# A change to a kernel

A Trainium2 kernel in raw Bass. Each change is traced through the code before it is run; then its result is given, and at the end why.

## The inputs

From the reference program:

~~~python
D_MODEL = 1024
BATCH = 1
SEQ = 512
DEPTH = 1
HEAD_DIM = 64
N_HEADS = 8
N_KV_HEADS = 2
GROUP = N_HEADS // N_KV_HEADS
WINDOW = 128
BLOCK = 128
ATTN_SCALE = HEAD_DIM ** -0.5
ATTN_WIDTH = N_HEADS * HEAD_DIM
KV_WIDTH = N_KV_HEADS * HEAD_DIM
CONV_GROUPS = 8
CONV_WIDTH = CONV_GROUPS * 64
CONV_K = 3
IN_WIDTH = ATTN_WIDTH + 2 * KV_WIDTH + 3 * CONV_WIDTH + 2 * D_MODEL
D_FF = 2816
FFN_CONV_K = 3
NORM_EPS = 1e-5
DEPTH_2 = 2
CHUNK = 64
MIX_WIDTH = D_MODEL
ATT_HEADS = 8
ATT_HEAD_DIM = 64
ATT_WIDTH = ATT_HEADS * ATT_HEAD_DIM
LEFT_CHUNKS = 8
BAND = (LEFT_CHUNKS + 1) * CHUNK
REL_CLIP = 256
RET_HEADS = 4
RET_HEAD_DIM = 128
RET_WIDTH = RET_HEADS * RET_HEAD_DIM
SPLIT_WIDTHS = (ATT_WIDTH, ATT_WIDTH, ATT_WIDTH, ATT_WIDTH,
                RET_WIDTH, RET_WIDTH, RET_WIDTH, RET_WIDTH)
IN_WIDTH_2 = sum(SPLIT_WIDTHS)
EPS = 1e-6
ROPE_BASE = 10000.0
NEG_INF = -1e30
_drawn_inputs = setup_inputs
def setup_inputs(seed=0):
    out = dict(first_inputs(seed))
    for name, value in second_inputs(seed + 1).items():
        if name != "x":
            out[name + "_2"] = value
    return out
def setup_inputs(seed=0):
    import zlib
    import numpy as np
    out = dict(_drawn_inputs(seed))
    spreads = {}
    factors = {'sinks': 7.599, 'ffn_norm': 2.922, 'rel_bias_2': 8.0, 'final_gain_2': 2.867}
    for name, (base, spread) in spreads.items():
        noise = np.random.default_rng([zlib.crc32(name.encode()), seed]).standard_normal(out[name].shape)
        drawn = base * np.exp(spread * noise) if base else spread * noise
        out[name] = __import__('jax').numpy.asarray(drawn.astype(out[name].dtype))
    for name, factor in factors.items():
        out[name] = (out[name] * factor).astype(out[name].dtype)
    return out
~~~

## The kernel

This version passes the check below. Parts that the changes do not touch are left out, as marked.

~~~python
from contextlib import ExitStack
import numpy as np
import concourse.bass as bass
from concourse import mybir
ACT = mybir.ActivationFunctionType
ALU = mybir.AluOpType
F32 = mybir.dt.float32
F32R = mybir.dt.float32r
I32 = mybir.dt.int32
AX = mybir.AxisListType
MASKED = -1e30
WARM = 10
ROUND = float(1.5 * 2 ** 23)
WH, WL, Z = 0, 3072, 6144
# ... lines 15 to 21 left out
AV, RVH, RVL = Z + 8192, Z + 12288, Z + 14336
YRH, YRL = AV, AV + 2048
QK = Z + 16384
K2P = Z + 20480
P2H, P2L = Z + 22528, Z + 24192
# ... lines 27 to 52 left out
PARTS = [list(range(0, 8)), list(range(8, 16)), list(range(16, 22))]
# ... lines 54 to 129 left out
class Queues:
# ... lines 131 to 134 left out
    def put(self, engine, name, after, fn, sem=None, step=1):
        if name is not None:
# ... lines 137 to 149 left out
    def T(self, name, after, fn):
        self.put("tensor", name, after, fn)
    def dma(self, name, after, out, src, sem, engine="sync"):
        self.put(engine, name, after, lambda e: e.dma_start(out, src), sem=sem, step=16)
    def emit(self, engine, e, sems):
        waited = {}
        for name, waits, fn, sem, step in self.q[engine]:
# ... lines 157 to 161 left out
            if name is not None:
                inst.then_inc(sems[sem], step)
def two_blocks_kernel(nc, w_units, consts, dmat, x, x_rows, pvec, positions, rel, gain, out, stop=None):
# ... lines 165 to 170 left out
    with ctx:
        RA = ctx.enter_context(nc.sbuf_tensor("RA", [128, R_COLS], F32R))
# ... lines 173 to 179 left out
        Q = Queues()
        A, V, G, T, dma = Q.A, Q.V, Q.G, Q.T, Q.dma
        def R(c, n=512, p0=0, p1=128):
            return RA[p0:p1, c:c + n]
# ... lines 184 to 191 left out
        def steps(ap, dims):
            return bass.AP(ap.tensor, ap.offset, [list(ap.ap[0])] + dims)
        def bank(b, n=512, c=0, p0=0, p1=128):
            return PS[b][p0:p1, c:c + n]
# ... lines 196 to 203 left out
        def func(dst, src, f, scale=1.0, bias=0.0, accum=None):
            if accum is None:
# ... lines 206 to 217 left out
        def ts(dst, src, s1, op0, s2=None, op1=None):
            if s2 is None:
# ... lines 220 to 223 left out
        def mmul(dst, a, b, start, stop_):
            return lambda e: e.matmul(dst, a, b, start=start, stop=stop_)
        freed, held = {}, set()
        def take(x):
            assert x not in held, x
            held.add(x)
            return freed.pop(x, [])
        def free(x, *names):
            held.discard(x)
            freed[x] = list(names)
        def in_step(chains):
            chains = [c for c in chains if c is not None]
            while chains:
                chains = [c for c in chains if next(c, 0) is None]
        def staggered(chains):
            chains = list(chains)
# ... lines 240 to 267 left out
        def prepare_to(u):
            while prepared[0] <= min(u, NU - 1):
# ... lines 270 to 273 left out
                wait = [f"raw.{v}"]
                if 3 <= v < f3:
                    wait.append(f"gemm.{keys[v - 3]}")
                if v == f3:
                    wait.append("gemm.1g7")
                if v == f3 + 4:
                    wait.append("1s.10.1")
                A(f"wh.{v}", wait, copy(R(h, n), F(RAW + 1024 * (v % 3), n)))
# ... lines 282 to 288 left out
        def mm3(o, sh, sl, mh, ml, start, stop_, after=(), name=None):
            T(None, after, mmul(o, sh, mh, start, False))
            T(None, [], mmul(o, sh, ml, False, False))
            T(name, [], mmul(o, sl, mh, False, stop_))
        def gemm_tall(key, b, xh, xl, nk=8, xafter=None, lead=2):
            u = unit(key, lead)
            h, l = w_slot[u]
            for k in range(nk):
                after = [f"wl.{u}"] + take(f"bank{b}") if k == 0 else []
                if xafter is not None:
                    after = after + xafter(k)
                mm3(bank(b), R(h + 128 * k, 128), R(l + 128 * k, 128), R(xh(k)), R(xl(k)),
# ... lines 301 to 303 left out
        def gemm_pair(keys_, banks, xh, xl, nk=8, xafter=None):
            us = [unit(keys_[0]), index[keys_[1]]]
            for k in range(nk):
                for key, u, b in zip(keys_, us, banks):
                    h, l = w_slot[u]
                    after = [f"wl.{u}"] + take(f"bank{b}") if k == 0 else []
                    if xafter is not None:
                        after = after + xafter(k)
                    mm3(bank(b), R(h + 128 * k, 128), R(l + 128 * k, 128), R(xh(k)), R(xl(k)),
                        k == 0, k == nk - 1, after, f"gemm.{key}" if k == nk - 1 else None)
                at_half()
        def gemm_wide(key, ks, banks, xh, xl, first, last, xafter):
            u = unit(key)
            h, l = w_slot[u]
            for i, k in enumerate(ks):
                for m, b in enumerate(banks):
# ... lines 320 to 325 left out
                    fin = i == 1 and m == len(banks) - 1
                    mm3(bank(b), R(h + c, 128), R(l + c, 128), R(xh(k)), R(xl(k)),
                        first and i == 0, last and i == 1, after, f"gemm.{key}" if fin else None)
                if i == 0:
                    at_half()
        def gemm_first(key, banks, xh, xl):
            h, l = w_slot[0]
            for i in range(2):
                halves = ((h, xh, [f"xh.{i}", f"wh.0.{i}"]), (h, xl, [f"xl.{i}"]), (l, xh, [f"wl.0.{i}"]))
                for n, (w, xop, after) in enumerate(halves):
                    for m, b in enumerate(banks):
                        fin = f"gemm.{key}" if i == 1 and n == 2 and m == 3 else None
                        T(fin, after if m == 0 else [], mmul(bank(b), R(w + 512 * i + 128 * m, 128), R(xop(i)),
                                                             i == 0 and n == 0, False))
        def token_major(key, ks, places, colw, first, last, xafter=None, high=XH, low=XL):
# ... lines 341 to 343 left out
            for i, k in enumerate(ks):
                for t in range(4):
# ... lines 346 to 349 left out
                    if xafter is not None:
# ... lines 351 to 353 left out
                    fin = f"gemm.{key}" if n == 4 * len(ks) - 1 else None
                    o = bank(b, colw, c)
                    mh, ml = R(hw + colw * i, colw), R(lw + colw * i, colw)
                    sh, sl = R(high + 512 * k + 128 * t, 128), R(low + 512 * k + 128 * t, 128)
                    T(None, after, mmul(o, sh, mh, st, False))
                    T(None, [], mmul(o, sh, ml, False, False))
                    T(fin, [], mmul(o, sl, mh, False, sp))
# ... lines 361 to 373 left out
        def turn_squares(tag, src, b, after):
            for t in range(4):
                T(f"{tag}.sT" if t == 3 else None, after + ["ident"] + take(f"bank{b}") if t == 0 else [],
# ... lines 377 to 381 left out
        def col_rstd(tag, ms, dst, tmp, after, n=4, rows=None):
# ... lines 383 to 386 left out
            V(tag, [f"{tag}.u"], stt(F(dst, n) if rows is None else rows, F(tmp, n), 1.5, F(dst, n), ALU.add, ALU.mult))
        def bit_rstd(tag, ss, ms, dst, tmp, after, scale, eps, E=G):
            if ss is not None:
# ... lines 390 to 396 left out
            for n in range(3):
                last = tag if n == 2 else f"{tag}.y{n}"
                E(f"{tag}.t{n}", [prev], mul(t, F(ms, 4), y))
                if E is V:
# ... lines 401 to 420 left out
        def spread(tag, col, b, after):
            for t in range(4):
                T(tag if t == 3 else None, after + ["ident"] + take(f"bank{b}") if t == 0 else [],
# ... lines 424 to 478 left out
        for n in range(WARM):
            T(None, ["z1a"] if n == 0 else [], mmul(bank(7), R(K2A, 128), R(K2A), True, True))
# ... lines 481 to 507 left out
        def stacked_q(key, b, qa, qb, after, bias=None, scale=1.0, src=None):
            of = (lambda p: bank(b, 512, 0, p, p + 64)) if src is None else (lambda p: F(src[0], 512, p, p + 64))
            for n, (q, p) in enumerate(((qa, 0), (qb, 64))):
                f = ACT.Copy if bias is None else ACT.Identity
                bb = 0.0 if bias is None else F(bias, 1, p, p + 64)
                A(f"{key}.h{n}", after, func(R(q, 512, p, p + 64), of(p), f, scale=scale, bias=bb))
            yield
            for n, (q, p) in enumerate(((qa, 0), (qb, 64))):
                dst, hi = R(q, 512, 64 - p, 128 - p), Rf(q, 512, p, p + 64)
                if bias is None:
# ... lines 518 to 520 left out
                V(f"{key}.l{n}", [f"{key}.h1" if src is None else f"{key}.h{n}"], fn)
            free(f"bank{b}" if src is None else src[1], f"{key}.l1")
        def stacked_k(key, b, k1a, k1b, k2a, k2b, after, zeroed, bias=None, src=None):
            of = (lambda p: bank(b, 512, 0, p, p + 64)) if src is None else (lambda p: F(src[0], 512, p, p + 64))
            for n, (k1, p, d) in enumerate(((k1a, 0, 0), (k1b, 64, 64), (k1a, 0, 64), (k1b, 64, 0))):
                f = ACT.Copy if bias is None else ACT.Identity
                bb = 0.0 if bias is None else F(bias, 1, p, p + 64)
                A(f"{key}.h{n}", after, func(R(k1, 512, d, d + 64), of(p), f, bias=bb))
            yield
            for n, (k1, k2, p) in enumerate(((k1a, k2a, 0), (k1b, k2b, 64))):
                dst, hi = R(k2, 512, p, p + 64), Rf(k1, 512, p, p + 64)
                if bias is None:
# ... lines 533 to 535 left out
                V(f"{key}.l{n}", [f"{key}.h3" if src is None else f"{key}.h{n}", zeroed], fn)
            free(f"bank{b}" if src is None else src[1], f"{key}.l1", f"{key}.h3")
        def stacked_scores(o, q, k1, k2, i, k0, nk, after, name):
            T(None, after, mmul(o, R(q + 128 * i, 128), R(k1 + k0, nk), True, False))
            T(name, [], mmul(o, R(q + 128 * i, 128), R(k2 + k0, nk), False, True))
# ... lines 541 to 661 left out
        def a_transpose(s):
            n, g = stages[s]
            pr = PR + 1024 * (s % 2)
            for j in range(2 if n else 1):
                b = 6 + j
                for t in range(4):
                    after = [f"pm.{s}", "identr"] + take(f"bank{b}") if t == 0 else []
                    T(f"pT.{s}.{j}" if t == 3 else None, after,
# ... lines 670 to 680 left out
        def a_values(s):
            n, g = stages[s]
            nb = 2 if n else 1
            for j in range(nb):
                kb = n - nb + 1 + j
                after = [f"pTl.{s}.{j}"]
                if j == 0:
                    after = after + take("bank3") + (["vl"] if s == 0 else [])
                v = R(VV + 256 * kb + 128 * g, 128)
                T(None, after, mmul(bank(3), v, R(P1H + 512 * j), j == 0, False))
                T(f"at.{s}" if j == nb - 1 else None, [], mmul(bank(3), v, R(P1L + 512 * j), False, j == nb - 1))
            for j in range(nb):
                free(f"pt1.{j}", f"at.{s}")
        def both_halves(tag, after, head, dst):
# ... lines 695 to 698 left out
            free("bank3", tag)
# ... lines 700 to 710 left out
        def a_slot(s, evacuate):
# ... lines 712 to 717 left out
            fin = a_finish(s - 3) if 0 <= s - 3 < 8 else iter(())
# ... lines 719 to 721 left out
            for c in (fin, split, fin, soft, split, evac):
                next(c, 0)
            in_step([soft, evac, fin])
        A("identr", ["ident"], copy(U(TI, 128), F(ID, 128)))
        slot = 0
        for t in range(4):
            for w in ("cc", "cx", "cb"):
# ... lines 729 to 731 left out
                if slot == 0:
                    for i in range(4):
                        T("vT" if i == 3 else None, ["vf"] + take("bank7") if i == 0 else [],
# ... lines 735 to 802 left out
        B8 = list(range(8))
# ... lines 804 to 825 left out
        for m in range(8):
# ... lines 827 to 839 left out
            for k in range(4):
                mm3(bank(ba), R(hw + 128 * k, 128), R(lw + 128 * k, 128), R(AH + 512 * k), R(AL + 512 * k),
                    k == 0, k == 3, [f"wl.{u}", "al.7"] + take(f"bank{ba}") if k == 0 else [],
                    f"br{m}.a" if k == 3 else None)
            for k in range(4):
                c = 512 + 128 * k
                mm3(bank(bc), R(hw + c, 128), R(lw + c, 128), R(CH + 512 * k), R(CL + 512 * k),
# ... lines 847 to 854 left out
        def squares(tag, m, after, acc, engine=V):
# ... lines 856 to 1006 left out
        for l in range(2):
# ... lines 1008 to 1087 left out
            def split_values(places):
                for t in places:
                    src, dh, dl = stacked_v("av", t, AV + 1024 * t, [])
                    rc = F(rcol + t, 1)
                    A(f"{pre}avh.{t}", [f"gemm.{l}v3", f"{pre}rcol"], func(dh, src, ACT.Copy, scale=rc))
                    V(f"{pre}avl.{t}", [f"{pre}avh.{t}"], stt(dl, src, rc, dh.bitcast(F32), ALU.mult, ALU.subtract))
                    free(f"bank{t}", f"{pre}avl.{t}")
# ... lines 1095 to 1149 left out
            def half_scores(h, half):
                item = h // 2 if h < 8 else h - 4
                cols = item_cols(item)
                for n, i in enumerate(((3, 0), (2, 1))[half]):
# ... lines 1154 to 1160 left out
                    else:
                        after = after + [f"{l}q{item}.l", f"{l}k{item}.l"]
                        j = 3 - i
                        mm3(bank(b, w), R(cols[2] + 128 * j, 128), R(cols[3] + 128 * j, 128),
# ... lines 1165 to 1167 left out
                    free(f"qk{item % 2}k", f"{pre}s.{h}.1")
            def half_soft(h, half):
                pair = ((3, 0), (2, 1))[half]
                for n, i in enumerate(pair):
                    b = 4 + n
                    w = 128 * (i + 1)
                    pc = PB + hoff[i]
                    if h >= 8:
                        V(f"{pre}pn.{h}.{i}", [f"{pre}s.{h}.{i}", f"{pre}D.{h}"] + take(f"pb{i}"),
                          mul(F(pc, w), bank(b, w), F(DT + 512 * (h % 2), w)))
                        free(f"bank{b}", f"{pre}pn.{h}.{i}")
                        continue
                    sc = SB + hoff[i]
                    nm = F(NM + i, 1)
                    hk = HK + 512 * (h % 2) + 127 + 128 * i
                    V(f"{pre}m.{h}.{i}", [f"{pre}s.{h}.{i}", f"{pre}hk.{h}", "fill.1"] + take(f"sb{i}"),
                      lambda e, sc=sc, w=w, b=b, hk=hk, nm=nm: e.tensor_tensor_reduce(
                          F(sc, w), bank(b, w), steps(F(hk, 1), [[-1, w]]), -1.0, 3.0e38, ALU.add, ALU.min, nm))
                    free(f"bank{b}", f"{pre}m.{h}.{i}")
                    A(f"{pre}e.{h}.{i}", [f"{pre}m.{h}.{i}"] + take(f"pb{i}"), func(
                        F(pc, w), F(sc, w), ACT.Exp, scale=-1.0, bias=nm, accum=F(DE + i, 1)))
                    free(f"sb{i}", f"{pre}e.{h}.{i}")
                yield
                if h < 8:
                    half_store(h, half)
                if half == 1:
                    last = f"{pre}pn.{h}.1" if h >= 8 else f"{pre}m.{h}.1"
                    free(f"{'hk' if h < 8 else 'dt'}{h % 2}", last)
                    if h + 2 < 12:
                        load_head(h + 2)
            def half_store(h, half):
                pair = ((3, 0), (2, 1))[half]
                V(f"{pre}vt.{h}.{half}", [f"{pre}e.{h}.{i}" for i in pair] + take("vt"), lambda e: e.transpose(
                    steps(F(VT, 1), [[32, 5], [160, 4], [1, 32]]), F(PB + 640 * half, 640).rearrange(
                        "p (t c j) -> p t c j", t=5, c=4)))
                for i in pair:
                    free(f"pb{i}", f"{pre}vt.{h}.{half}")
                for a in range(4):
                    dma(f"{pre}st.{h}.{half}" if a == 3 else f"{pre}st.{h}.{half}.{a}",
                        [f"{pre}vt.{h}.{half}"] + (take(f"turned{half}") if a == 0 else []),
                        bass.AP(turned[half].tensor, turned[half].offset + 160 * a, [[640, 32], [20480, 4], [1, 160]]),
                        steps(F(VT, 1, 32 * a, 32 * a + 32), [[160, 4], [1, 160]]), f"st{half}")
                free("vt", f"{pre}st.{h}.{half}")
                if half == 1:
                    V(f"{pre}r.{h}", [f"{pre}e.{h}.{i}" for i in range(4)] + ["fill.2"], recip(
                        steps(F(RDC, 1), [[8, 4], [1, 1]]), F(DE, 4).rearrange("p (i o) -> p i o", o=1)))
                    V(f"{pre}rt.{h}", [f"{pre}r.{h}"] + take("rdt"), lambda e: e.transpose(F(RDT, 32), F(RDC, 32)))
            def half_load(h, half):
                dma(f"{pre}ld.{h}.{half}", [f"{pre}st.{h}.{half}"] + take(f"tp{half}"),
                    TPF[0:128, 640 * half:640 * half + 640], turned[half], f"ld{half}")
                free(f"turned{half}", f"{pre}ld.{h}.{half}")
                if half == 1:
                    dma(f"{pre}rs.{h}", [f"{pre}rt.{h}"] + take(f"rows{h % 2}"),
                        rows[h % 2].rearrange("(n j) -> n j", j=32), FA[0:128:8, RDT:RDT + 32], "rs")
                    free("rdt", f"{pre}rs.{h}")
            def spread_rows(h):
                p = 64 * (h % 2)
                dma(f"{pre}rl.{h}", [f"{pre}rs.{h}", "gemm.0q0"] + (take("db") if h % 2 == 0 else []), Rf(DB, 512, p, p + 64),
                    rows[h % 2].rearrange("(o n) -> o n", o=1).to_broadcast([64, 512]), "rl")
                free(f"rows{h % 2}", f"{pre}rl.{h}")
            def half_split(h, half):
                parts = []
                for n, i in enumerate(((3, 0), (2, 1))[half]):
                    w = 128 * (i + 1)
                    if h < 8:
                        tile = (hoff[i] - 640 * half) // 128
                        src = steps(TPF[0:128, 640 * half + 32 * tile:640 * half + 32 * tile + 1],
                                    [[32, i + 1], [160, 4], [1, 32]])
                        d = lambda c, i=i: steps(R(c + 128 * i, 128), [[384, i + 1], [32, 4], [1, 32]])
                        parts.append((i, src, d(P2H), d(P2L), f"{pre}ld.{h}.{half}", None))
                    else:
                        c = 512 * (3 - i)
                        parts.append((i, F(PB + hoff[i], w), R(P2H + c, w), R(P2L + c, w), f"{pre}pn.{h}.{i}", f"pb{i}"))
                for i, src, dh, dl, done, where in parts:
                    A(f"{pre}ph.{h}.{i}", [done] + take(f"p2.{i}"), copy(dh, src))
                yield
                for i, src, dh, dl, done, where in parts:
                    V(f"{pre}pl.{h}.{i}", [f"{pre}ph.{h}.{i}"], sub(dl, src, dh.bitcast(F32)))
                    if where:
                        free(where, f"{pre}pl.{h}.{i}")
# ... lines 1248 to 1269 stand in the diff
                if h < 8:
                    yield from both_halves(f"{pre}yr.{h}", [f"{pre}o.{h}"] + (take("acc") if h % 2 == 0 else []), h % 2, ACC)
                    if h % 2:
                        p = h // 2
                        G(f"{pre}ym.{p}", [f"{pre}yr.{h}", f"{pre}yr.{h - 1}", f"{pre}gt.{p}"],
                          mul(F(ACC), F(ACC), F(SG + 512 * (p % 2))))
                        free(f"sg{p % 2}", f"{pre}ym.{p}")
                        G(f"{pre}yg.{p}", [f"{pre}ym.{p}", f"{pre}rl.{h}", f"{pre}rl.{h - 1}"], mul(
                            F(ACC).rearrange("p (i a j) -> p i a j", i=4, a=4), F(ACC).rearrange("p (i a j) -> p i a j", i=4, a=4),
                            steps(Rf(DB, 1), [[32, 4], [128, 4], [1, 32]])))
                        free("db", f"{pre}yg.{p}")
                        def split():
                            A(f"{pre}yh.{p}", [f"{pre}yg.{p}"], copy(R(YAH + 512 * p), F(ACC)))
                            G(f"{pre}yl.{p}", [f"{pre}yh.{p}"], sub(R(YAL + 512 * p), F(ACC), Rf(YAH + 512 * p)))
                            free("acc", f"{pre}yl.{p}")
                        later.append(split)
                    return
                i, n = h - 4, h - 8
                A(f"{pre}oq.{h}", [f"{pre}o.{h}"] + take("ro"), func(F(RO), bank(3), ACT.Square))
                ob, obn = (OB, "ob") if h % 2 == 0 else (SB + hoff[3], "sb3")
                A(f"{pre}oc.{h}", [f"{pre}o.{h}"] + take(obn), copy(F(ob), bank(3)))
                free("bank3", f"{pre}oc.{h}")
                def statistics():
                    turn_squares(f"{pre}n{h}", RO, 7, [f"{pre}oq.{h}"])
                    free("ro", f"{pre}n{h}.sT")
                    V(f"{pre}n{h}.ss", [f"{pre}n{h}.sT"], lambda e: e.tensor_reduce(
                        F(SS, 4), bank(7).rearrange("p (t f) -> p t f", t=4), AX.X, ALU.add))
                    if h < ROWED:
                        free("bank7", f"{pre}n{h}.ss")
                        V(f"{pre}n{h}.m", [f"{pre}n{h}.ss"], ts(F(MS, 4), F(SS, 4), 1.0 / 128, ALU.mult, eps, ALU.add))
                        col_rstd(f"{pre}n{h}", MS, RC, TMP, [f"{pre}n{h}.m"], rows=FA[0:128, RDC:RDC + 32:8])
                    else:
                        head_rstd(f"{pre}n{h}", 7, [f"{pre}n{h}.ss"], 1.0 / 128, eps)
                        free("bank7", f"{pre}n{h}")
                    if h < ROWED:
                        V(f"{pre}n{h}.T", [f"{pre}n{h}"] + take("rdt"), lambda e: e.transpose(F(RDT, 32), F(RDC, 32)))
                        dma(f"{pre}rs.{h}", [f"{pre}n{h}.T"] + take(f"rows{h % 2}"),
                            rows[h % 2].rearrange("(n j) -> n j", j=32), FA[0:128:8, RDT:RDT + 32], "rs")
                        free("rdt", f"{pre}rs.{h}")
                        midway.append(fetch_rows)
                    elif l == 1 and h == 11:
                        midway.append(lambda: midway.append(scale_and_gate))
                    else:
                        midway.append(scale_and_gate)
                def fetch_rows():
                    dma(f"{pre}rl.{h}", [f"{pre}rs.{h}"] + take("db"), Rf(DB, 512),
                        rows[h % 2].rearrange("(o n) -> o n", o=1).to_broadcast([128, 512]), "rl")
                    free(f"rows{h % 2}", f"{pre}rl.{h}")
                    midway.append(scale_and_gate)
                def scale_and_gate():
                    t, tn = t_slot()
                    if h < ROWED:
                        parts = lambda c: F(c).rearrange("p (i a j) -> p i a j", i=4, a=4)
                        V(f"{pre}on.{h}", [f"{pre}rl.{h}", f"{pre}oc.{h}"] + take(tn), mul(
                            parts(t), parts(ob), steps(Rf(DB, 1), [[32, 4], [128, 4], [1, 32]])))
                        free("db", f"{pre}on.{h}")
                    else:
                        spread(f"{pre}n{h}.rb", RC, 7, [f"{pre}n{h}"])
                        V(f"{pre}on.{h}", [f"{pre}n{h}.rb", f"{pre}oc.{h}"] + take(tn), mul(F(t), F(ob), bank(7)))
                        free("bank7", f"{pre}on.{h}")
                    free(obn, f"{pre}on.{h}")
                    V(f"{pre}yg.{i}", [f"{pre}on.{h}", f"{pre}gt.{i}"], mul(F(t), F(t), F(SG + 512 * (i % 2))))
                    free(f"sg{i % 2}", f"{pre}yg.{i}")
                    def split():
                        A(f"{pre}yh.{i}", [f"{pre}yg.{i}", f"{pre}o.7"], copy(R(YRH + 512 * n), F(t)))
                        V(f"{pre}yl.{i}", [f"{pre}yh.{i}"], sub(R(YRL + 512 * n), F(t), Rf(YRH + 512 * n)))
                        free(tn, f"{pre}yl.{i}")
                    later.append(split)
                midway.append(statistics)
            scores_at = {}
            for h in range(8):
                scores_at.setdefault(2 * h, []).append((h, 0))
                scores_at.setdefault(2 * h + 1, []).append((h, 1))
            for h, (s0, s1) in zip(range(8, 12), RET_SLOTS):
                scores_at.setdefault(s0, []).append((h, 0))
                scores_at.setdefault(s1, []).append((h, 1))
            def pieces_after(s, evacuate=lambda: iter(())):
                lag = lambda d, ret: [p for p in scores_at.get(s - d, []) if (p[0] >= 8) == ret]
                vals = [h for (h, half) in lag(3, False) + lag(2, True) if half == 1]
                turns = lag(2, False) + lag(1, True)
# ... lines 1350 to 1403 left out
            for s, name in enumerate(SLOTS):
                key = f"{l}{name}"
                i = int(name[1])
                if name[0] == "v":
# ... lines 1408 to 1412 left out
                    def evacuate(part=part, gg=gg, places=places, key=key):
# ... lines 1414 to 1416 left out
                        for two in range(2):
                            pair = (2 * two, 2 * two + 1)
                            col = lambda t: 512 * t + 256 * part
                            for t in pair:
                                bt, ct = places[t]
                                A(f"{pre}rvh.{part}.{t}", [f"gemm.{key}"], copy(R(RVH + col(t), 256), bank(bt, 256, ct)))
                            for t in pair:
                                bt, ct = places[t]
                                V(f"{pre}rvl.{part}.{t}", [f"{pre}rvh.{part}.{pair[1]}"], sub(
                                    R(RVL + col(t), 256), bank(bt, 256, ct), Rf(RVH + col(t), 256)))
                            free(f"bank{bt}", f"{pre}rvl.{part}.{t}")
# ... lines 1428 to 1463 left out
            hm = [K2P, K2P + 1024, RVH, RVH + 1024]
# ... lines 1465 to 1467 left out
            def f_mm(t, half, k, u, c=0, n=512, tag=None, b=None):
                b = fb[t][half] if b is None else b
# ... lines 1470 to 1478 left out
                T(None, after, mmul(o, sh, wh, k == 0, False))
                T(None, [], mmul(o, sh, wl, False, False))
                T((tag or f"f.{t}.{half}") if k == 7 else None, [], mmul(o, sl, wh, False, k == 7))
            FS, CORR = columns(12), columns(1)
            FG = RAW
            KH = RAW + 1024
            def f_add(t, n, half, c0, w, done, b=None):
                c = xtm[t] + 512 * half + c0
                b = fb[t][half] if b is None else b
# ... lines 1488 to 1500 left out
            def f_finish(t):
                ms, rc, tmp = MS + t, RC + t, TMP + t
                fs = lambda n: F(FS + 3 * t + n, 1)
                low, high = F(xtm[t]), F(xtm[t] + 512)
                f_piece(t, 0, 0, 0, 512, f"f.{t}.0")
                V(f"fa.{t}", [f"fq.{t}.0"], ts(F(ms, 1), fs(0), 1.0 / 1024, ALU.mult, 4 * eps, ALU.add))
                V(f"fk.{t}", ["fgain"], mul(low, low, F(FG)))
# ... lines 1508 to 1515 left out
                A(f"fo.{t}.0", [f"fr.{t}", f"fk.{t}"], func(low, low, ACT.Copy, scale=F(rc, 1)))
                V(f"fo.{t}.1", [f"fr.{t}", "fgain"], stt(high, high, F(rc, 1), F(FG + 512), ALU.mult, ALU.mult))
# ... lines 1518 to 1523 left out
            def f_finish_last(t):
                ms, r, tmp, c = F(MS + t, 1), F(RC + t, 1), F(TMP + t, 1), F(CORR, 1)
                fs = lambda n: F(FS + 3 * t + n, 1)
                x, low, high = xtm[t] + 512, F(xtm[t]), F(KH)
# ... lines 1528 to 1538 left out
                V(f"fk.{t}", ["fgain"], mul(low, low, F(FG)))
# ... lines 1540 to 1551 left out
                A(f"fo.{t}.0", [f"fr.{t}", f"fk.{t}"], func(low, low, ACT.Copy, scale=tmp))
                V(f"fo.{t}.1", [f"fr.{t}", "fkh.1"], ts(high, high, tmp, ALU.mult))
                put_out(t, 1, high)
                put_out(t, 0, low, "scalar")
# ... lines 1556 to 1596 left out
def lay_out(inputs):
# ... lines 1598 to 1619 left out
    pv[:, PV_BIN + 4:PV_BIN + 34] = b[512:].reshape(30, 128).T
    pv[:, PV_CW:PV_CW + 12] = a["conv_w"][0].reshape(3, 4, 128).transpose(2, 1, 0).reshape(128, 12)
    pv[:, PV_FC:PV_FC + 132] = a["ffn_conv_w"][0].reshape(3, 44, 128).transpose(2, 1, 0).reshape(128, 132)
    pv[:, PV_G1:PV_G1 + 8] = a["mix_norm"][0].reshape(8, 128).T
    pv[:, PV_G2:PV_G2 + 8] = a["ffn_norm"][0].reshape(8, 128).T
    pv[:, PV_GF:PV_GF + 8] = a["final_norm"].reshape(8, 128).T
    pv[:, PV_GN:PV_GN + 8] = a["norm_gain_2"][0].reshape(8, 128).T
    pv[:, PV_GN + 8:PV_GN + 16] = a["norm_gain_2"][1].reshape(8, 128).T
# ... lines 1628 to 1630 left out
    return {"w_units": w, "consts": consts, "dmat": dm, "x": np.ascontiguousarray(a["x"][0].T.reshape(8, 128, 512)),
# ... lines 1632 to 1645 left out
~~~

## The check

Each version is built for the chip and then run in the instruction-level simulator with its race detector on. The run must end, and the outputs must be finite and agree with the reference within bounds. A version can fail by a data race, a semaphore race, a deadlock, NaN or inf, wrong values, a read of memory that it has not written, or a refusal by the build. The simulator fills memory that was never written with NaN and refuses most reads of bytes that still belong to an earlier tile.

## Change 1, to the kernel above

~~~diff
--- before.py
+++ after.py
@@ -1248,22 +1248,23 @@
                 if h < 8:
                     free(f"tp{half}", *[f"{pre}pl.{h}.{i}" for i in ((3, 0), (2, 1))[half]])
             def head_values(h):
+                after = take("bank3") + [f"{pre}ph.{h}.{i}" for i in range(4)]
+                after = after + ([f"{pre}avl.3"] if h < 8 else [f"{pre}rvl.1.3"])
+                def product(j, values, p, wait=(), name=None, opens=False):
+                    w = 512 - 128 * j
+                    T(name, list(wait), mmul(bank(3, w, 128 * j), R(values(j), 128), R(p + 512 * j, w), opens, name is not None))
+                if h < 8:
+                    high = low = lambda j: AV + 1024 * j + 128 * h
+                else:
+                    high, low = (lambda j: RVH + 512 * j + 128 * (h - 8)), (lambda j: RVL + 512 * j + 128 * (h - 8))
                 for j in range(4):
-                    w = 512 - 128 * j
-                    after = []
-                    if j == 0:
-                        after = take("bank3") + [f"{pre}pl.{h}.{i}" for i in range(4)]
-                        after = after + ([f"{pre}avl.3"] if h < 8 else [f"{pre}rvl.1.3"])
-                    o = bank(3, w, 128 * j)
-                    ph, pl = R(P2H + 512 * j, w), R(P2L + 512 * j, w)
-                    fin = f"{pre}o.{h}" if j == 3 else None
-                    if h < 8:
-                        v = R(AV + 1024 * j + 128 * h, 128)
-                        T(None, after, mmul(o, v, ph, j == 0, False))
-                        T(fin, [], mmul(o, v, pl, False, j == 3))
-                    else:
-                        s = 512 * j + 128 * (h - 8)
-                        mm3(o, R(RVH + s, 128), R(RVL + s, 128), ph, pl, j == 0, j == 3, after, fin)
+                    product(j, high, P2H, after if j == 0 else (), opens=j == 0)
+                    if h >= 8:
+                        product(j, low, P2H)
+                product(3, high, P2L, [f"{pre}pl.{h}.3"])
+                for j in range(3):
+                    product(j, high, P2L, [f"{pre}pl.{h}.{i}" for i in range(4)] if j == 0 else (),
+                            f"{pre}o.{h}" if j == 2 else None)
                 for i in range(4):
                     free(f"p2.{i}", f"{pre}o.{h}")
             def head_finish(h):
~~~

### Trace

1. Hunk walk, all inside `head_values(h)`.
 - The opening wait list `after` becomes `take("bank3")`, the four `ph.{h}.{i}`, and `avl.3` or `rvl.1.3`. It used to hold the four `pl`.
 - New helper `product` issues one matmul into `bank(3, w, 128*j)` with `w = 512 - 128*j`. `start` comes from `opens`, `stop` from `name is not None`.
 - `high`/`low` choose columns in AV (h < 8) or RVH/RVL (h >= 8).
 - New order: all P2H products, with the low values interleaved for h >= 8. Then j = 3 on P2L behind `pl.{h}.3`, then j = 0, 1, 2 on P2L behind all four `pl`. The name `o.{h}` moves to j = 2.

2. Are all terms kept?
 - For h < 8 the old pair per j was v·ph and v·pl. The new code issues `product(j, high, P2H)` for j = 0..3 and `product(j, high, P2L)` for 3, 0, 1, 2. That is eight matmuls both times.
 - For h >= 8, `mm3` gave RVH·ph, RVH·pl, RVL·ph. The new code gives high·P2H, low·P2H, high·P2L, twelve in all.
 - Columns: h = 9, j = 2 gives `RVH + 1024 + 128`, equal to the old `s = 512*2 + 128`. The terms match; only the fp32 addition order differs.

3. Does accumulation still open and close properly? `opens=j == 0` is set on one matmul, with w = 512, so it overwrites the whole bank. The Trainium skill's PSUM page says `first_mm` clears the bits of the bank in the written quadrants, and later matmuls add where the bit is set. Every later product lies inside those 512 columns.
 - The matmul carrying `stop` is now j = 2, columns 256..511. Before it was j = 3, columns 384..511. Neither covers the bank, and the same page says `last_mm` behaves as 0x0. The sum is sound.

4. Is `o.{h}` still a true end mark? It sits on the last matmul issued. The TensorE page says matmuls start and complete in program order, so `o.{h}` follows every product. `free(f"p2.{i}", f"{pre}o.{h}")` hands P2H and P2L to the next head only after that. The Vector reads of P2H by `pl` are also behind it, since the j = 0 P2L product waits on all four `pl`.

5. Are P2H reads covered by `ph`? `A(f"{pre}ph.{h}.{i}", ...)` writes `dh` in P2H for each i. All four are waited on before the first product. The V instruction `pl` meanwhile only reads P2H, so it and TensorE both read. The P2H phase closes.

6. Who writes the bytes of `product(3, high, P2L, [f"{pre}pl.{h}.3"])`? The read is P2L + 1536, width 128.
 - h < 8: `steps(R(c + 128 * i, 128), [[384, i + 1], [32, 4], [1, 32]])`. For i = 3 the blocks start at 384, 768, 1152, 1536. For i = 2 they start at 256, 640, 1024; for i = 1 at 128, 512; for i = 0 at 0. Only i = 3 reaches 1536, so `pl.{h}.3` is the right name.
 - h >= 8: `c = 512 * (3 - i)` and `R(P2L + c, w)` with `w = 128 * (i + 1)`. For i = 3, c = 0 and the width is 512, columns 0..511. For i = 2 the range is 512..895; for i = 1, 1024..1279; for i = 0, c = 1536, columns 1536..1663.
 So for retention heads the bytes are written by `pl.{h}.0`, while the wait names `pl.{h}.3`.

7. Does `pl.{h}.3` imply `pl.{h}.0`? `half_split` with half 0 runs over `(3, 0)`, so `parts` is i = 3, then i = 0. The Vector loop issues `pl.{h}.3`, then `pl.{h}.0`. The wait is for the earlier of two, so it says nothing of the later. The wait that covers i = 0 is on the next product, j = 0, which is issued afterwards on TensorE. By name, the write of P2L + 1536 and this read are not ordered.

8. Can another wait cover it by accident?
 - `ph.{h}.0` comes before `pl.{h}.0`, so it does not help. `rvl.1.3` concerns the values.
 - `ph.{h}.2` waits on `pn.{h}.2`, a Vector instruction. If that stands after `pl.{h}.0` on the Vector queue, the wait on `ph.{h}.2` brings the order along.
 - The queue position depends on `RET_SLOTS` and on `pieces_after`. `turns = lag(2, False) + lag(1, True)` suggests that half 0 is split one slot after its scores. With s1 = s0 + 1, that is the slot of half 1's softmax step. `half_soft` issues `pn` before its yield and `half_split` issues `pl` after its own, so stepped together `pn.{h}.2` would come first and would not cover `pl.{h}.0`.
 - The values come at lag 2 after half 1, so other TensorE waits may fall between: `half_scores` of a later head taking bank 4 from a later `pn`, or gemm waits. The printed lines do not fix these. The last head, h = 11, has no later head's scores to lend such a wait.
 The deciding slot table and the body of `pieces_after` are left out. Accidental cover is possible, and would have to hold for four retention heads in each of two layers.

9. What would an uncovered read give? P2L + 1536 would still hold the previous occupant's low half, or a half-written one: finite residues of the split. The eight P2H-phase matmuls ahead of the read make it likely that Vector has finished in time, so values would probably be right. The detector, however, looks for order and not for time, so the failure would be named as a race.

10. Deadlock? The TensorE queue now begins a head earlier and stops midway on `pl`, which depends on `ph` and Vector order, not on `o.{h}`. The `ph` and `pl` of this head do not need this head's products. No cycle appears.

11. Operands: `product` uses R views of RA, the same tensor and widths as before, with the bank 3 output at most 512 fp32. Nothing new for the build to refuse. For h < 8, AV reads stay behind `avl.3`, whose Vector predecessors include `avl.0` to `avl.2` and which waits on `avh.3`.

12. Weighing: sums, flags, frees and attention heads hold. The one fault is the retention layout, where j = 3 pairs with i = 0 but the wait is for i = 3, the earlier instruction. Only an unseen neighbouring wait could order it. The forecast is a data race on P2L + 1536 between Vector's `pl.{h}.0` and TensorE's j = 3 product for h >= 8, with accidental ordering as the way to a pass.

Verdict before the run: it fails with a data race (chance of passing: 36 in 100).

### Result

The version failed with a data race.

~~~text
RaceCondition: Single-core race (core 0)
READ(RA) without proper synchronization with prior op WRITE(RA) which is DVE instruction #858, but this READ is only synchronized with DVE instructions through #857.
Prior Instruction I-4216 : DVE TensorTensor wait:S[s_scalar]>=554 out=[dt.float32r@RA_set+31872:[[36864, 128], [1, 128]]] in=[dt.float32@FA_set+13056:[[18728, 128], [1, 128]], dt.float32@RA_set+30208:[[36864, 128], [1, 128]]] op=AluOpType.subtract  update:S[s_vector]++1
Current Instruction I-9808 :  PE Matmult wait:S[s_vector]>=793 out=[dt.float32@ps3_set+384:[[512, 128], [1, 128]]] in=[dt.float32r@RA_set+31872:[[36864, 128], [1, 128]], dt.float32r@RA_set+19968:[[36864, 128], [1, 128]]] start_tensor_calc=False stop_tensor_calc=False tile_size=(128, 128) tile_position=(0, 0) 
~~~

## Trying a fix

Steps 6 and 7 found this: for h = 8 PE reads RA+31872, which is P2L + 1536, into ps3+384. DVE #858 is `pl.8.0`; the read is synchronized only through #857. The wait must name i = 0 for retention heads and keep i = 3 for attention heads.

~~~diff
--- before.py
+++ after.py
@@ -1262,5 +1262,5 @@
                     if h >= 8:
                         product(j, low, P2H)
-                product(3, high, P2L, [f"{pre}pl.{h}.3"])
+                product(3, high, P2L, [f"{pre}pl.{h}.{3 if h < 8 else 0}"])
                 for j in range(3):
                     product(j, high, P2L, [f"{pre}pl.{h}.{i}" for i in range(4)] if j == 0 else (),
~~~

For h >= 8 the wait now names the Vector write of P2L + 1536; for h < 8 it stays on i = 3, the only writer there. Both names exist before `head_values` can use their bytes, and neither depends on `o.{h}`, so no cycle is added. All later P2L products wait for all four `pl`, and P2H stays behind `ph`. The remaining risk is a second race in left-out lines that the first one hid, which looks small. Chance of passing: 93 in 100.

The patched version passed the check.

The pass confirms that naming `pl.{h}.0` for retention heads orders the read of P2L + 1536; the patched version was not run on a chip. The patch cures the fault without a needless wait: it names the one writer of those columns in each layout. The P2H products still start before the `pl` waits, so the change keeps its purpose. No other printed place needs mending.

## Why change 1 failed

The rule that decides the case, from the message, is that a read must be synchronized with the last write of its bytes; a wait for an earlier Vector instruction does not cover a later one. Before the change, all four `pl` were waited on before the first product, so the layout did not matter. A chip is exposed too: the skill's architecture page says engines run in parallel and synchronize only through semaphores, so stale low halves could be multiplied (not run).

The trace in hindsight. The forecast was right, and steps 6 and 7 decided it. Step 10's "now begins a head earlier" holds only in the sense that a head's products start after its `ph` instead of its `pl`; none is shown to move ahead by a whole head. Step 8 rested on the unseen `RET_SLOTS` and the unprinted rest of `pieces_after`, and its remark that h = 11 has "no later head's scores" was a guess, since slot order is not printed. Step 11's `avl.0` to `avl.2` order depends on an unprinted `places`. The result settles step 8's main doubt for h = 8: no other wait covered the read. The pass of the patched version bears out the terms, flags and frees of steps 2 to 4, and shows no deadlock, as step 10 expected.

To carry over. When one wait on all parts is split into a wait per part, compute the writer of each operand's columns separately for every layout sharing the code; here part i lies at different columns for attention and retention heads.
